# Two adaLN transformer blocks with convolution, windowed attention and gated feed-forward

A Trainium2 kernel in raw Bass, and a series of changes to it. Each change is traced through the code, then its result is given.

The kernel applies two conditioned transformer blocks to 256 rows of width 2048, held in `x`. The sync engine streams weights into a four-slot ring `raw`; the scalar engine copies each tile to `w_hi`, the Vector engine subtracts to form `w_lo`, and TensorE accumulates three products per tile in PSUM. Alongside, modulation weights pass through the two halves of `ada`, and the Vector engine folds them into `acc0` and `acc1` one unit at a time. Pool builds constants and a skewed position-bias table through DRAM. The SBUF buffers sit at fixed offsets and many share bytes across phases, so semaphores, such as `hi_ready`, `lo_ready`, `tile_used`, `ada_used` and `x_ready`, keep writers behind readers.

## The inputs

The reference program's inputs, by name, type and shape:

~~~text
x: float32 [1, 256, 2048]
c: float32 [1, 2048]
ada_w: float32 [1, 2048, 12288]
ada_b: float32 [1, 12288]
mix_pre_g: float32 [1, 2048]
mix_post_g: float32 [1, 2048]
w_in: float32 [1, 2048, 5120]
conv_w: float32 [1, 31, 1024]
conv_b: float32 [1, 1024]
conv_ln_g: float32 [1, 1024]
conv_ln_b: float32 [1, 1024]
w_out: float32 [1, 2048, 2048]
ffn_pre_g: float32 [1, 2048]
ffn_post_g: float32 [1, 2048]
w_gate: float32 [1, 2048, 5632]
w_up: float32 [1, 2048, 5632]
w_down: float32 [1, 5632, 2048]
c_2: float32 [1, 2048]
ctx_2: float32 [1, 256, 2048]
c_ctx_2: float32 [2048]
norm_mix_g_2: float32 [1, 2048]
norm_ffn_g_2: float32 [1, 2048]
w_ada_2: float32 [1, 2048, 12288]
b_ada_2: float32 [1, 12288]
na_w_qkv_2: float32 [1, 2048, 6144]
na_q_g_2: float32 [1, 128]
na_k_g_2: float32 [1, 128]
na_rpb_2: float32 [1, 16, 15, 31]
na_w_o_2: float32 [1, 2048, 2048]
gm_w_in_2: float32 [0, 2048, 8192]
gm_v_g_2: float32 [0, 4096]
gm_w_s_2: float32 [0, 16, 128, 128]
gm_b_s_2: float32 [0, 16, 128]
gm_w_out_2: float32 [0, 4096, 2048]
sc_w_in_2: float32 [0, 2048, 6144]
sc_conv_w_2: float32 [0, 3, 2048]
sc_w_out_2: float32 [0, 2048, 2048]
ffn_w_up_2: float32 [1, 2048, 11008]
ffn_conv_w_2: float32 [1, 3, 11008]
ffn_conv_b_2: float32 [1, 11008]
ffn_w_down_2: float32 [1, 5504, 2048]
~~~

## The kernel

This version passes the check below. Parts that the changes do not touch are left out, as marked.

~~~python
from contextlib import ExitStack
import concourse.bass as bass
from concourse import mybir
F32 = mybir.dt.float32
F32R = mybir.dt.float32r
ALU = mybir.AluOpType
ACT = mybir.ActivationFunctionType
AX = mybir.AxisListType.X
P = 128
D = 2048
KD = D // P
SEQ = 256
NT = SEQ // P
HD = 128
C = 512
GH = C // HD
TILE = 1024
RING = 4
CT = KD * C // TILE
H1 = 8
TAPS = 31
FF1 = 5632
FF2 = 5504
NCH = FF1 // C
TAILC = FF2 - (NCH - 1) * C
H2 = 16
GRID = 64
ROWS = SEQ // GRID
RPB_H, RPB_W = 15, 31
DR = 2 * ROWS - 1
LANES = 2 * GRID
NEG = -1e30
SCALE = float(HD) ** -0.5
RMS_EPS = 1e-6
LN_EPS = 1e-5
T_AG = 0
# ... lines 37 to 44 left out
T_END = T_DOWN2 + 2 * (FF2 // P)
UNITS = 2 * KD
(A_SH1, A_SC1, A_G1, A_SH2, A_SC2, A_G2, B_SH1, B_SC1, B_G1, B_SH2, B_SC2, B_G2) = range(12)
def program(nc, ins, out):
    ctx = ExitStack()
    with ctx:
        names = [0]
        base = -(-nc.sbuf_base // 64) * 64
        def at(name, shape, offset, dt=F32):
            return nc.alloc_sbuf_tensor_at(name, shape, dt, offset=base + offset)
        KB = 1024
        x = at("x", [P, NT, D], 0)
        tmp = at("tmp", [P, D], 16 * KB)
        nat_a = at("nat_a", [P, NT, C], 16 * KB)
        nat_b = at("nat_b", [P, NT, C], 20 * KB)
        prob = at("prob", [P, 2, C], 16 * KB)
        h_hi = at("h_hi", [P, KD, SEQ], 24 * KB, F32R)
        h_lo = at("h_lo", [P, KD, SEQ], 40 * KB, F32R)
        raw = at("raw", [P, RING, TILE], 56 * KB)
        w_hi = at("w_hi", [P, RING, TILE], 72 * KB, F32R)
        w_lo = at("w_lo", [P, RING, TILE], 88 * KB, F32R)
        ada = at("ada", [P, 2, TILE], 104 * KB)
        acc0 = at("acc0", [P, D], 112 * KB)
        acc1 = at("acc1", [P, D], 120 * KB)
        ff = at("ff", [P, 48, SEQ], 128 * KB)
        hc_hi = at("hc_hi", [P, KD, SEQ], 144 * KB, F32R)
        hc_lo = at("hc_lo", [P, KD, SEQ], 160 * KB, F32R)
        PADT = TAPS - 1 + SEQ
        u_pad = at("u_pad", [P, H1, PADT], 144 * KB)
        causal = at("causal", [P, NT, SEQ], 154 * KB)
        cvec = at("cvec", [P, 24 + H1 * TAPS], 156 * KB)
        mean1 = at("mean1", [P, P], 158 * KB)
        rstd_ln = at("rstd_ln", [P, SEQ], 159 * KB)
        st_vec = at("st_vec", [112, P], 128 * KB)
        st_c24 = at("st_c24", [24, P], 128 * KB + 512)
# ... lines 80 to 83 left out
        E = 176 * KB
# ... lines 85 to 101 left out
        vecs = at("vecs", [P, 112], S0 + 1024)
        cact = at("cact", [P, 48], S0 + 1472)
        fcw = at("fcw", [P, 4, 86], S0 + 1664)
        qg = at("qg", [P, HD], S0 + 3040)
# ... lines 106 to 109 left out
        eps_ln = at("eps_ln", [P, 1], S0 + 4992)
        assert base + S0 + 5024 <= nc.sbuf_usable_end
        ps = ctx.enter_context(nc.psum_tensor("ps", [P, 8, C], F32))
        table_d = nc.dram_tensor("rpb_table", (H2 * DR, GRID, LANES), F32, kind="Internal").ap()
        skew_d = nc.dram_tensor("rpb_skewed", (GRID, H2 * DR, GRID), F32, kind="Internal").ap()
        def sem(name):
            return ctx.enter_context(nc.semaphore(name))
        raw_landed = [sem(f"raw_landed{i}") for i in range(RING)]
        hi_ready = sem("hi_ready")
        lo_ready = sem("lo_ready")
        tile_used = sem("tile_used")
        ada_landed = [sem(f"ada_landed{i}") for i in range(2)]
        ada_used = sem("ada_used")
        acc_clear = sem("acc_clear")
        acc_bias = [sem(f"acc_bias{i}") for i in range(3)]
        vec_landed = sem("vec_landed")
        small_landed = sem("small_landed")
        x_landed = sem("x_landed")
        ctx_landed = sem("ctx_landed")
        post_landed = sem("post_landed")
        out_landed = sem("out_landed")
        const_ready = sem("const_ready")
        pool_step = sem("pool_step")
        table_landed = sem("table_landed")
        bias_landed = [sem(f"bias_landed{i}") for i in range(2)]
# ... lines 135 to 180 left out
        PER_GROUP = 2 * GH
        block = ctx.enter_context(nc.Block())
        @block.sync
        def _(sp):
            def tile_cols(T, j, w, j2, col, width=C):
                s = j % RING
                dst = raw[:, s, 0:2 * width].rearrange("p (k n) -> p k n", k=2)
                src = w.rearrange("(k p) n -> p k n", p=P)[:, 2 * j2:2 * j2 + 2, bass.ds(col, width)]
                sp.wait_ge(lo_ready, T + j + 1)
                sp.dma_start(dst, src).then_inc(raw_landed[s], 16)
            def tile_rows(T, j, w, row):
                s = j % RING
                src = w[bass.ds(row, P), j % 2 * TILE:(j % 2 + 1) * TILE]
                sp.wait_ge(lo_ready, T + j + 1)
                sp.dma_start(raw[:, s, :], src).then_inc(raw_landed[s], 16)
            def unit(w, sec, n, row, half):
                src = w[bass.ds(row, P), sec * D + half * TILE:sec * D + (half + 1) * TILE]
                sp.wait_ge(ada_used, n + 1)
                sp.dma_start(ada[:, half, :], src).then_inc(ada_landed[half], 16)
            def bias_row(n, which, b, sec):
                acc = (acc0, acc1, tmp)[which]
                sp.wait_ge(acc_clear, n)
                sp.dma_start(acc[0:1, :], b[0:1, sec * D:(sec + 1) * D]).then_inc(acc_bias[which], 16)
            w_in, w_out1, w_gate, w_up1, w_down1 = (ins[k][0] for k in ("w_in", "w_out", "w_gate", "w_up", "w_down"))
            w_qkv, w_o2, w_up2, w_down2 = (ins[k][0] for k in ("na_w_qkv_2", "na_w_o_2", "ffn_w_up_2", "ffn_w_down_2"))
            ada1, ada2 = ins["ada_w"][0], ins["w_ada_2"][0]
            b1, b2 = ins["ada_b"], ins["b_ada_2"]
            bias_row(1, 1, b1, 0)
            bias_row(2, 0, b1, 1)
            for sec in range(2):
                with sp.Fori(0, KD) as k:
                    for half in range(2):
                        unit(ada1, sec, k * 2 + (UNITS * sec + half), k * P, half)
            def ag(i, j):
                tile_cols(T_AG + 2 * CT * i, j, w_in, j % CT, (3 + j // CT) * H1 * HD + C * i)
            def qkv1(i, j):
                tile_cols(T_QKV1 + 3 * CT * i, j, w_in, j % CT, j // CT * H1 * HD + C * i)
            for j in range(3):
                ag(0, j)
            bias_row(3, 0, b1, 2)
            for i in range(2):
                for n in range(2 * CT):
                    j = n + 3
                    if j < 2 * CT:
                        ag(i, j)
                    elif i == 0:
                        ag(1, j - 2 * CT)
                    else:
                        qkv1(0, j - 2 * CT)
                    unit(ada1, 2, UNITS * 2 + 2 * CT * i + n, (KD // 2 * i + n // 2) * P, n % 2)
            bias_row(4, 1, b1, 3)
            for i in range(2):
                for n in range(3 * CT):
# ... lines 234 to 240 left out
                    if n < 2 * CT:
                        unit(ada1, 3, UNITS * 3 + 2 * CT * i + n, (KD // 2 * i + n // 2) * P, n % 2)
            def rows_pairs(T0, w, pairs, per_pair=0, sec=0, n0=0, ada_w=None, start=0):
                with sp.Fori(start, pairs) as i:
                    for j in range(4):
                        tile_rows(T0 + i * 4, j + 3, w, i * (2 * P) + (j + 3) // 2 * P)
                        if j < per_pair:
                            unit(ada_w, sec, n0 + i * per_pair + j, i * (per_pair // 2 * P) + j // 2 * P, j % 2)
            bias_row(5, 1, b1, 4)
            rows_pairs(T_OUT1, w_out1, KD // 2 - 1, 4, 4, UNITS * 4, ada1)
            def gate_up(T0, w_g, w_u, off):
                def one(i, j):
                    if j < CT:
                        tile_cols(T0 + CT + i * (2 * CT), j, w_u, j, off + i * C)
                    else:
                        tile_cols(T0 + CT + i * (2 * CT), j, w_g, j - CT, i * C + C)
                return one
# ... lines 258 to 272 left out
            for j in range(3):
                one(0, j)
            def ff1_loop(start, end, w, sec, n0):
                with sp.Fori(start, end) as i:
                    for n in range(2 * CT):
# ... lines 278 to 298 left out
            def qkv2(i, j):
                tile_cols(T_QKV2 + i * (3 * CT), j, w_qkv, j % CT, i * C + j // CT * D)
# ... lines 301 to 328 left out
            LASTP = NCH - 2
            TT = T_FF2 + CT + LASTP * 2 * CT
            def tail(j):
                if j < CT:
                    one(LASTP, j)
                elif j < 2 * CT:
                    tile_cols(TT, j, w_up2, j - CT, (NCH - 1) * C, TAILC)
                elif j < 3 * CT:
                    tile_cols(TT, j, w_up2, j - 2 * CT, FF2 + (NCH - 1) * C, TAILC)
# ... lines 338 to 342 left out
            LP = FF2 // P // 2 - 1
            for j in range(3, 6):
                tile_rows(T_DOWN2 + 4 * LP, j, w_down2, (2 * LP + j // 2) * P)
            for t in range(NT):
                sp.wait_ge(x_ready, 3 * NT + t + 1)
                sp.dma_start(out[0, t * P:(t + 1) * P, :], x[:, t, :]).then_inc(out_landed, 16)
            sp.wait_ge(out_landed, 16 * NT)
        @block.gpsimd
        def _(pool):
            steps = [0]
            def link(ins_):
                steps[0] += 1
                ins_.then_inc(pool_step, 1)
                pool.wait_ge(pool_step, steps[0])
            link(pool.memset(ident[:, :], 0.0))
            pool.memset(eps_rms[:, :], RMS_EPS)
            pool.memset(eps_ln[:, :], LN_EPS)
            pool.memset(ones[:, :], 1.0).then_inc(const_ready, 1)
            pool.affine_select(out=ident[:, :], in_=ident[:, :], compare_op=ALU.not_equal, fill=1.0, base=0,
                               pattern=[[-1, P]], channel_multiplier=1).then_inc(const_ready, 1)
            pool.memset(mean1[:, :], 1.0 / (H1 * HD)).then_inc(const_ready, 1)
            pool.memset(u_pad[:, :, :], 0.0).then_inc(const_ready, 1)
            link(pool.memset(causal[:, :, :], 0.0))
            pool.affine_select(out=causal[:, :, :], in_=causal[:, :, :], compare_op=ALU.is_ge, fill=NEG, base=0,
                               pattern=[[P, NT], [-1, SEQ]], channel_multiplier=1).then_inc(const_ready, 1)
            link(pool.memset(tab[:, :], 0.0))
            rpb = ins["na_rpb_2"][0]
            lo_dr, lane = RPB_H // 2 - (ROWS - 1), GRID - 1 - RPB_W // 2
            for h in range(H2):
                pool.dma_start(tab[h * DR:(h + 1) * DR, lane:lane + RPB_W],
                               rpb[h, lo_dr:lo_dr + DR, :]).then_inc(table_landed, 16)
            pool.wait_ge(table_landed, 16 * H2)
            pool.dma_start(table_d, tab[:, :].unsqueeze(1).broadcast_to([H2 * DR, GRID, LANES])).then_inc(table_landed, 16)
            pool.wait_ge(table_landed, 16 * (H2 + 1))
            pool.dma_start(skew_s[:, :, :], bass.AP(table_d.tensor, GRID - 1,
                                                          [[LANES - 1, GRID], [GRID * LANES, H2 * DR], [1, GRID]]))\
                .then_inc(table_landed, 16)
            pool.wait_ge(table_landed, 16 * (H2 + 2))
            W, WH = 16, 8
            v = skew_s[:, :, 0:GRID - W]
            link(pool.affine_select(out=v, in_=v, compare_op=ALU.is_ge, fill=NEG, base=WH,
                                    pattern=[[0, H2 * DR], [1, GRID - W]], channel_multiplier=-1))
            v = skew_s[:, :, W:GRID]
            link(pool.affine_select(out=v, in_=v, compare_op=ALU.is_gt, fill=NEG, base=WH - W,
                                    pattern=[[0, H2 * DR], [-1, GRID - W]], channel_multiplier=1))
            pool.dma_start(skew_d, skew_s[:, :, :]).then_inc(table_landed, 16)
            pool.wait_ge(table_landed, 16 * (H2 + 3))
            def unit_bias(i, u):
                c = u % 2
                pool.wait_ge(max_ready, i * PER_GROUP + (UNITS1 + u - 1))
                for r in range(2):
                    src = skew_d[:, bass.ds(i * (GH * DR) + (u // 2 * DR + ROWS - 1 - 2 * c - r), ROWS), :]
                    pool.dma_start(bias_t[r * GRID:(r + 1) * GRID, c, :],
                                   src.rearrange("p a b -> p (a b)")).then_inc(bias_landed[c], 16)
            with pool.Fori(0, 4) as i:
                for u in range(PER_GROUP):
                    unit_bias(i, u)
        @block.scalar
        def _(act):
            steps = [0]
            def link(ins_):
                steps[0] += 1
                ins_.then_inc(act_step, 1)
                act.wait_ge(act_step, steps[0])
            def hi(T, j):
                s = j % RING
                act.wait_ge(raw_landed[s], T * (16 // RING) + 16 * (j // RING + 1))
                act.wait_ge(tile_used, T + j + 1)
                act.activation(w_hi[:, s, :], raw[:, s, :], ACT.Copy).then_inc(hi_ready, 1)
            def chunk_wait(T, j):
                act.wait_ge(tile_used, T + (j + RING))
            act.wait_ge(const_ready, 1)
            rows = ("c", "c_2", "c_ctx_2", "mix_pre_g", "ffn_pre_g", "norm_mix_g_2", "norm_ffn_g_2")
            for n, name in enumerate(rows):
                v = ins[name]
                v = v.rearrange("(r n) -> r n", n=P) if len(v.shape) == 1 else v.rearrange("a (r n) -> (a r) n", n=P)
                act.dma_start(st_vec[KD * n:KD * (n + 1), :], v).then_inc(vec_landed, 16)
            act.dma_start(x[:, :, :], ins["x"][0].rearrange("(t p) d -> p t d", p=P)).then_inc(x_landed, 16)
            for n, name in enumerate(("conv_b", "conv_ln_g", "conv_ln_b")):
# ... lines 422 to 428 left out
            act.wait_ge(tr_done[0], 1)
            act.activation(cact[:, :], ps[:, 6, 0:48], ACT.Silu).then_inc(cact_ready, 1)
            act.activation(vecs[:, :], ps[:, 6, 0:112], ACT.Copy).then_inc(tr_free[0], 1)
            act.wait_ge(tr_done[1], 1)
# ... lines 433 to 438 left out
            def row_squares(n, src, hold=None):
                if hold is not None:
                    act.wait_ge(*hold)
                act.activation(junk[:, :], src, ACT.Square, accum_out=stat[:, 56 + n % 2:57 + n % 2]).then_inc(ss_ready, 1)
                act.wait_ge(ss_ready, n + 1)
                act.activation(stat[:, 58 + n % 2:59 + n % 2], stat[:, 56 + n % 2:57 + n % 2], ACT.Sqrt,
                               scale=1.0 / D, bias=eps_rms[:, :]).then_inc(std_ready, 1)
            def h_hi_parts(n0, dst):
                for n in range(4 * NT):
                    act.wait_ge(hf_ready, n0 + n + 1)
                    t, e = n // 4, n % 4
                    act.activation(dst[:, 4 * e:4 * e + 4, t * P:(t + 1) * P],
                                   h_f[:, n % 2, :].rearrange("p (k n) -> p k n", k=4), ACT.Copy).then_inc(hhi_ready, 1)
            act.wait_ge(x_landed, 16)
            for t in range(NT):
                row_squares(t, x[:, t, :])
            for j in range(3):
                hi(T_AG, j)
            h_hi_parts(0, h_hi)
            act.wait_ge(const_ready, 5)
            with act.Fori(0, 2) as i:
                T = T_AG + i * (2 * CT)
                for n in range(2 * CT):
                    hi(T, n + 3)
                chunk_wait(T, 2 * CT)
                for t in range(NT):
                    s = act.activation(nat_a[:, t, :], ps[:, 2 + t, :], ACT.Sigmoid)
                s.then_inc(pair_free[1], 1)
                for b in range(2):
                    act.wait_ge(tr_done[b], i + (M["u"] + 1))
                    act.activation(u_pad[:, bass.ds(i * GH + 2 * b, 2), TAPS - 1:PADT],
                                   ps[:, 6 + b, :].rearrange("p (g n) -> p g n", g=2), ACT.Copy).then_inc(tr_free[b], 1)
            def attention(U, Mb, nkt, head):
# ... lines 472 to 486 left out
            with act.Fori(0, 2) as i:
                T = T_QKV1 + i * (3 * CT)
                Mb = i * 6 + M["qkv1"]
                def evacuate(dst, b):
                    for t in range(NT):
                        s = act.activation(dst[:, t, :], ps[:, 2 * b + t, :], ACT.Copy)
                    s.then_inc(pair_free[b], 1)
                def transposed(dst, m_):
                    for b in range(2):
                        act.wait_ge(tr_done[b], m_ + 1)
                        act.activation(dst[:, 2 * b:2 * b + 2, 0:SEQ],
                                       ps[:, 6 + b, :].rearrange("p (g n) -> p g n", g=2), ACT.Copy).then_inc(tr_free[b], 1)
# ... lines 499 to 526 left out
            def stage_hi(F, k, src):
                act.activation(f_hi[:, k % 2, :], src, ACT.Copy).then_inc(fhi_ready, 1)
            def rows_phase(T0, F0, K):
                def one_k(k):
                    return ff[:, bass.ds(k, 1), :].rearrange("p o n -> p (o n)")
                act.wait_ge(tile_used, T0 + RING)
                stage_hi(F0, 0, one_k(0))
                with act.Fori(0, K // 2 - 1) as i:
                    T = T0 + i * 4
# ... lines 536 to 541 left out
                T = T0 + 4 * (K // 2 - 1)
# ... lines 543 to 551 left out
            def y_squares(n, Tend):
                act.wait_ge(tile_used, Tend + RING)
                for t in range(NT):
                    row_squares(n + t, ps[:, 4 * t:4 * t + 4, :].rearrange("p b n -> p (b n)"))
# ... lines 556 to 560 left out
            def gate_act():
                for t in range(NT):
                    s = act.activation(sig[:, t, :], ps[:, t, :], ACT.Silu)
                s.then_inc(pair_free[0], 1)
            def act_transposed(i):
                for b in range(2):
                    act.wait_ge(tr_done[b], i + (M["ffn1"] + 1))
                    act.activation(ff[:, bass.ds(i * GH + 2 * b, 2), :],
                                   ps[:, 6 + b, :].rearrange("p (g n) -> p g n", g=2), ACT.Copy).then_inc(tr_free[b], 1)
# ... lines 570 to 573 left out
            with act.Fori(0, NCH - 1) as i:
                T = T_FF1 + CT + i * (2 * CT)
# ... lines 576 to 581 left out
            T = T_FF1 + CT + (NCH - 1) * 2 * CT
# ... lines 583 to 599 left out
            with act.Fori(0, 4) as i:
                T = T_QKV2 + i * (3 * CT)
                Mb = i * 7 + M["qkv2"]
                SQ = i * 3 + 1
                def squares(b, n):
                    act.wait_ge(sq_read, SQ + n)
                    act.activation(p_t[:, :, :], ps[:, 2 * b:2 * b + 2, :], ACT.Square).then_inc(sq_ready, 1)
                    act.wait_ge(head_ss, i * 3 + (n + 1))
                    act.activation(stat[:, 16:24], stat[:, 8:16], ACT.Sqrt, scale=1.0 / HD,
                                   bias=eps_rms[:, :]).then_inc(head_std, 1)
                def transposed(dst, m_, at_):
                    for b in range(2):
                        act.wait_ge(tr_done[b], m_ + 1)
                        act.activation(dst[:, 2 * b:2 * b + 2, at_:at_ + SEQ],
                                       ps[:, 6 + b, :].rearrange("p (g n) -> p g n", g=2), ACT.Copy).then_inc(tr_free[b], 1)
# ... lines 615 to 641 left out
            def plain(dst, b):
                for t in range(NT):
                    s = act.activation(dst[:, t, :], ps[:, 2 * b + t, :], ACT.Copy)
                s.then_inc(pair_free[b], 1)
            def middle_tap(m_, col, groups, silu, CV):
                for b in range(2):
                    act.wait_ge(tr_done[b], m_ + 1)
                    for g in range(2 * b, min(2 * b + 2, groups)):
                        act.activation(conv_t[:, g, :], ps[:, 6 + b, g % 2 * SEQ:(g % 2 + 1) * SEQ], ACT.Identity,
                                       scale=fcw[:, 1, bass.ds(col + g, 1)],
                                       bias=fcw[:, 3, bass.ds(col + g, 1)]).then_inc(cv_ready, 1)
                if silu:
                    for b in range(2):
# ... lines 655 to 657 left out
            GC, UC = 0, FF2 // P
# ... lines 659 to 662 left out
            with act.Fori(0, NCH - 1) as i:
                T = T_FF2 + CT + i * (2 * CT)
# ... lines 665 to 672 left out
                for n in range(CT, 2 * CT):
                    if n == CT + 4:
                        middle_tap(m_ + 1, i * GH + UC, GH, False, 0)
                    hi(T, n + 3)
                chunk_wait(T, 2 * CT)
                plain(sig, 0)
            T = T_FF2 + CT + (NCH - 1) * 2 * CT
# ... lines 680 to 686 left out
            plain(act_n, 1)
            middle_tap(m_ + 1, GH * (NCH - 1) + UC, TAILC // P, False, 0)
            act.wait_ge(ff_ready, 2 * NCH + 1)
            rows_phase(T_DOWN2, F_DOWN2, FF2 // P)
        @block.vector
        def _(dve):
            steps = [0]
            def link(ins_, off=0):
                steps[0] += 1
                ins_.then_inc(dve_step, 1)
                dve.wait_ge(dve_step, off + steps[0])
            def lo(T, j):
                s = j % RING
                dve.wait_ge(hi_ready, T + (j + 1))
                dve.tensor_tensor(w_lo[:, s, :], raw[:, s, :], w_hi[:, s, :].bitcast(F32), ALU.subtract).then_inc(lo_ready, 1)
            def unit(n, k, half, vec, acc, then_ctx=None):
                dve.wait_ge(ada_landed[half], n * 8 + (16 - 8 * half))
                dve.wait_ge(ada_used, n + 1)
                a = acc[:, half * TILE:(half + 1) * TILE]
                ins_ = dve.scalar_tensor_tensor(out=a, in0=ada[:, half, :], scalar=cact[:, bass.ds(k + vec * KD, 1)],
                                                in1=a, op0=ALU.mult, op1=ALU.add)
                if then_ctx is not None:
                    a2 = then_ctx[:, half * TILE:(half + 1) * TILE]
                    ins_ = dve.scalar_tensor_tensor(out=a2, in0=ada[:, half, :], scalar=cact[:, bass.ds(k + 2 * KD, 1)],
                                                    in1=a2, op0=ALU.mult, op1=ALU.add)
                ins_.then_inc(ada_used, 1)
            def clear(acc):
                dve.memset(acc[:, :], 0.0).then_inc(acc_clear, 1)
            def shift_cols(M_, idx):
                for b in range(2):
                    dve.wait_ge(tr_done[b], M_ + 1)
                    dve.tensor_copy(cols[:, idx, 8 * b:8 * b + 8], ps[:, 6 + b, 0:8]).then_inc(tr_free[b], 1)
            def scale_cols(M_, idx, g):
                for b in range(2):
                    dve.wait_ge(tr_done[b], M_ + 1)
                    dve.scalar_tensor_tensor(out=cols[:, idx, 8 * b:8 * b + 8], in0=ps[:, 6 + b, 0:8], scalar=1.0,
                                             in1=vecs[:, g + 8 * b:g + 8 * b + 8], op0=ALU.add, op1=ALU.mult)\
                        .then_inc(tr_free[b], 1)
            def gate_rows(M_, post):
# ... lines 726 to 734 left out
            def rows_rstd(n):
                dve.wait_ge(std_ready, n + 1)
                r = stat[:, 60 + n % 2:61 + n % 2]
                link(dve.reciprocal(r, stat[:, 58 + n % 2:59 + n % 2]))
                return r
            def normalise(n, src):
                r = rows_rstd(n)
                dve.tensor_scalar(tmp[:, :], src, r, None, ALU.mult).then_inc(xn_ready, 1)
            def modulate(n0, M_, idx, dst, t):
                for e in range(4):
# ... lines 745 to 749 left out
                    dve.tensor_tensor(fv, ps[:, 6 + b, :].rearrange("p (k n) -> p k n", k=4),
                                      cols[:, idx, 4 * e:4 * e + 4].unsqueeze(2).to_broadcast([P, 4, P]), ALU.mult)\
                        .then_inc(tr_free[b], 1)
                    dve.wait_ge(tr_free[b], M_ + e // 2 + 1)
                    dve.tensor_tensor(fv, fv, cols[:, idx + 1, 4 * e:4 * e + 4].unsqueeze(2).to_broadcast([P, 4, P]),
                                      ALU.add).then_inc(hf_ready, 1)
                    dve.wait_ge(hhi_ready, n + 1)
                    d = dst[:, 4 * e:4 * e + 4, t * P:(t + 1) * P]
                    s = (h_hi if dst is h_lo else hc_hi)[:, 4 * e:4 * e + 4, t * P:(t + 1) * P]
                    dve.tensor_tensor(d, fv, s.bitcast(F32), ALU.subtract).then_inc(hlo_ready, 1)
            clear(acc1)
            clear(acc0)
            dve.wait_ge(cact_ready, 1)
            normalise(0, x[:, 0, :])
            for sec, acc in ((0, acc1), (1, acc0)):
                dve.wait_ge(acc_bias[1 - sec], 16)
                with dve.Fori(0, KD) as k:
                    for half in range(2):
                        unit(k * 2 + (UNITS * sec + half), k, half, 0, acc)
            shift_cols(M["a_sh1"], 1)
            scale_cols(M["a_sc1"], 0, 48)
            dve.wait_ge(tr_free[1], M["a_sc1"] + 1)
            clear(acc0)
            for t in range(NT):
                if t:
                    dve.wait_ge(xn_ready, 1)
                    dve.wait_ge(tr_done[1], M["x1"] + 2)
                    normalise(1, x[:, 1, :])
                if t == 0:
                    for j in range(3):
                        lo(T_AG, j)
                modulate(4 * t, M["x1"] + 2 * t, 0, h_lo, t)
            dve.wait_ge(acc_bias[0], 32)
            with dve.Fori(0, 2) as i:
                T = T_AG + i * (2 * CT)
                for n in range(2 * CT):
                    lo(T, n + 3)
                    unit(i * (2 * CT) + (UNITS * 2 + n), i * (KD // 2) + n // 2, n % 2, 0, acc0)
                dve.wait_ge(pair_free[1], i + 2)
                for t in range(NT):
                    s = dve.tensor_tensor(nat_b[:, t, :], ps[:, t, :], nat_a[:, t, :], ALU.mult)
                s.then_inc(pair_free[0], 1)
            clear(acc1)
            def softmax(U, nkt, bias, landed):
                for n in range(PER_GROUP + 1):
                    if n < PER_GROUP:
# ... lines 796 to 804 left out
                        link(dve.tensor_reduce(stat[:, 2 + b:3 + b], pr, AX, ALU.max), off[0])
                        dve.tensor_scalar(stat[:, b:b + 1], stat[:, 2 + b:3 + b], -1.0, None, ALU.mult).then_inc(max_ready, 1)
                    if n >= 1:
                        b = (n - 1) % 2
                        dve.wait_ge(exp_ready, U + n)
                        link(dve.reciprocal(stat[:, 6 + b:7 + b], stat[:, 4 + b:5 + b]), off[0])
                        pr = prob[:, b, 0:nkt * P]
                        dve.tensor_scalar(pr, pr, stat[:, 6 + b:7 + b], None, ALU.mult).then_inc(p_ready, 1)
            off = [0]
            TAP_OPS = GH * TAPS
            dve.wait_ge(const_ready, 5)
            dve.wait_ge(acc_bias[1], 32)
            for i in range(2):
                T = T_QKV1 + i * (3 * CT)
# ... lines 819 to 844 left out
            link(dve.reciprocal(rstd_ln[:, :], rstd_ln[:, :]))
            dve.tensor_tensor(cv, cv, rstd_ln[:, :].unsqueeze(1).to_broadcast([P, H1, SEQ]), ALU.mult).then_inc(ln_ready, 1)
            dve.wait_ge(post_landed, 16)
            gate_rows(M["a_g1"], True)
# ... lines 849 to 851 left out
            def stage_lo(F, k, src):
                dve.wait_ge(fhi_ready, F + 1)
                dve.tensor_tensor(f_lo[:, k % 2, :], src, f_hi[:, k % 2, :].bitcast(F32), ALU.subtract).then_inc(flo_ready, 1)
            def rows_pair(T, F, k0, units, last=False):
                def one_k(k):
                    return ff[:, bass.ds(k, 1), :].rearrange("p o n -> p (o n)")
                lo(T, 3)
                units(0)
                stage_lo(F + 1, 1, one_k(k0 + 1))
                lo(T, 4)
                units(1)
                lo(T, 5)
                units(2)
                if not last:
                    stage_lo(F + 2, 0, one_k(k0 + 2))
                lo(T, 6)
                units(3)
            def rows_first(F0):
                stage_lo(F0, 0, ff[:, 0, :])
# ... lines 871 to 876 left out
            rows_pair(T_OUT1 + 4 * i, F_OUT1 + 2 * i, 2 * i,
                      lambda j: unit(4 * i + UNITS * 4 + j, 2 * i + j // 2, j % 2, 0, acc1), last=True)
            def update(done, norm, n=0):
                for t in range(NT):
                    y = ps[:, 4 * t:4 * t + 4, :].rearrange("p b n -> p (b n)")
                    if t:
                        dve.wait_ge(x_ready, done + t)
                    if norm:
                        r = rows_rstd(n + t)
                        link(dve.scalar_tensor_tensor(out=scr[:, :], in0=y, scalar=r, in1=acc0[:, :],
                                                      op0=ALU.mult, op1=ALU.mult))
                    else:
                        link(dve.tensor_tensor(scr[:, :], y, acc0[:, :], ALU.mult))
                    xt = x[:, t, :]
                    dve.tensor_tensor(xt, xt, scr[:, :], ALU.add).then_inc(x_ready, 1)
            update(0, True, 2)
            dve.wait_ge(x_ready, NT)
            scale_cols(M["a_sc2"], 2, 64)
            def new_h(n, M_, idx, hf0, xr):
                for t in range(NT):
                    if t:
                        dve.wait_ge(tr_done[1], M_ + 2)
                    normalise(n + t, x[:, t, :])
                    modulate(hf0 + 4 * t, M_ + 2 * t, idx, h_lo, t)
            new_h(4, M["x2"], 2, 8, 0)
            def gate_up_1(start, end, units):
                with dve.Fori(start, end) as i:
                    T = T_FF1 + CT + i * (2 * CT)
# ... lines 905 to 911 left out
            def up_act(i):
                dve.wait_ge(tile_used, T_FF1 + 2 * CT + RING + i * (2 * CT))
                dve.wait_ge(pair_free[0], i + (USE0["gate1"] + 2))
                for t in range(NT):
                    s = dve.tensor_tensor(act_n[:, t, :], ps[:, 2 + t, :], sig[:, t, :], ALU.mult)
                s.then_inc(pair_free[1], 1)
# ... lines 918 to 921 left out
            def u_g2(i, n):
                if n % 2 == 0:
                    u = n // 2
                    unit(i * 8 + (UNITS * 5 + u), i * 4 + u // 2, u % 2, 0, acc0)
# ... lines 926 to 930 left out
            def u_sh1(i, n):
                if n % 2 == 0:
                    u = n // 2
                    unit(i * 8 + (UNITS * 6 + u - 32), i * 4 + (u // 2 - 16), u % 2, 1, acc1, tmp)
            gate_up_1(4, 8, u_sh1)
            gate_up_1(8, NCH - 1, lambda i, n: None)
            T = T_FF1 + CT + (NCH - 1) * 2 * CT
# ... lines 938 to 972 left out
            with dve.Fori(0, 4) as i:
                T = T_QKV2 + i * (3 * CT)
                S = 3 + 3 * PER_GROUP
# ... lines 976 to 994 left out
                def steps_of(n0):
                    for n in range(n0, n0 + CT):
                        lo(T, n + 3)
                        if n < 2 * CT:
                            which = n // 2 % 2
                            unit(i * 16 + (UNITS * 8 + n), i * 4 + n // 4, n % 2, 1, (acc0, acc1)[which])
                steps_of(0)
                head_norm(nat_a, 2, 0, qg)
# ... lines 1003 to 1010 left out
            off[0] = 0
            gate_rows(M["b_g1"], False)
            shift_cols(M["b_sh2"], 9)
            clear(acc1)
            dve.wait_ge(acc_bias[1], 112)
            rows_first(F_OUT2)
            with dve.Fori(0, KD // 2 - 1) as i:
                rows_pair(T_OUT2 + i * 4, F_OUT2 + i * 2, i * 2,
                          lambda j: unit(i * 4 + (UNITS * 10 + j), i * 2 + j // 2, j % 2, 1, acc1))
            i = KD // 2 - 1
            rows_pair(T_OUT2 + 4 * i, F_OUT2 + 2 * i, 2 * i,
                      lambda j: unit(4 * i + UNITS * 10 + j, 2 * i + j // 2, j % 2, 1, acc1), last=True)
            dve.wait_ge(tile_used, T_FF2 + RING)
            update(2 * NT, False)
            dve.wait_ge(x_ready, 3 * NT)
            scale_cols(M["b_sc2"], 8, 96)
            new_h(12, M["x7"], 8, 32, 0)
            clear(acc0)
            for n in range(CT):
                lo(T_FF2, n + 3)
            dve.wait_ge(acc_bias[0], 80)
            dve.tensor_copy(stat[:, 62:63], stat[:, 63:64]).then_inc(ff_ready, 1)
            def outer_taps(m_, col, groups, CV):
                for b in range(2):
                    gs = range(2 * b, min(2 * b + 2, groups))
                    dve.wait_ge(cv_ready, CV + gs[-1] + 1)
                    for g in gs:
                        z = ps[:, 6 + b, g % 2 * SEQ:(g % 2 + 1) * SEQ]
                        y = conv_t[:, g, 1:SEQ]
                        s = dve.scalar_tensor_tensor(out=y, in0=z[:, 0:SEQ - 1], scalar=fcw[:, 0, bass.ds(col + g, 1)],
                                                     in1=y, op0=ALU.mult, op1=ALU.add)
                    link(s, off[0])
                    for g in gs:
                        z = ps[:, 6 + b, g % 2 * SEQ:(g % 2 + 1) * SEQ]
                        y = conv_t[:, g, 0:SEQ - 1]
                        s = dve.scalar_tensor_tensor(out=y, in0=z[:, 1:SEQ], scalar=fcw[:, 2, bass.ds(col + g, 1)],
                                                     in1=y, op0=ALU.mult, op1=ALU.add)
                    s.then_inc(tr_free[b], 1)
            def times_gate(m_, i, groups):
                for b in range(2):
                    n = min(2, groups - 2 * b)
                    dve.wait_ge(tr_free[b], m_ + 1)
                    dve.wait_ge(sig_ready, i * 2 + (b + 1))
                    dve.tensor_tensor(ff[:, bass.ds(i * GH + 2 * b, n), :], conv_t[:, 2 * b:2 * b + n, :],
                                      gate_t[:, 2 * b:2 * b + n, :], ALU.mult).then_inc(ff_ready, 1)
            def gate_up_2(start, end, units):
                S = 4
                with dve.Fori(start, end) as i:
                    off[0] = (i - start) * S
                    before = steps[0]
                    T = T_FF2 + CT + i * (2 * CT)
# ... lines 1062 to 1076 left out
            def u_g2b(i, n):
                if n % 2 == 0:
                    u = n // 2
                    unit(i * 8 + (UNITS * 11 + u), i * 4 + u // 2, u % 2, 1, acc0)
            gate_up_2(0, 4, u_g2b)
            gate_up_2(4, NCH - 1, lambda i, n: None)
            i = NCH - 1
            T = T_FF2 + CT + i * 2 * CT
# ... lines 1085 to 1090 left out
            times_gate(m_ + 1, i, TAILC // P)
            gate_rows(M["b_g2"], False)
            K = FF2 // P
            dve.wait_ge(ff_ready, 2 * NCH + 1)
            rows_first(F_DOWN2)
            with dve.Fori(0, K // 2 - 1) as i:
                rows_pair(T_DOWN2 + i * 4, F_DOWN2 + i * 2, i * 2, none)
            i = K // 2 - 1
            lo(T_DOWN2 + 4 * i, 3)
            stage_lo(F_DOWN2 + 2 * i + 1, 1, ff[:, 2 * i + 1, :])
            lo(T_DOWN2 + 4 * i, 4)
            lo(T_DOWN2 + 4 * i, 5)
            stage_lo(F_DOWN2 + 2 * i + 2, 0, ff[:, 2 * i + 2, :])
            dve.wait_ge(tile_used, T_END + RING)
            update(3 * NT, False)
        @block.tensor
        def _(pe):
            pe.sem_inc(lo_ready, RING)
            pe.sem_inc(tile_used, RING)
            pe.sem_inc(ada_used, 2)
            for s in pair_free:
                pe.sem_inc(s, 1)
            def bank_free(b, m_):
                if not (isinstance(m_, int) and m_ == 0):
                    pe.wait_ge(tr_free[b], m_)
            def chunk(T, j0, targets, width=C, middle=None):
                for j in range(CT):
# ... lines 1118 to 1121 left out
                    for (hi_, lo_, pair, use) in targets:
                        if j == 0:
                            pe.wait_ge(pair_free[pair], use + 1)
                        for kk in range(2):
# ... lines 1126 to 1128 left out
                            for t in range(NT):
                                o = ps[:, 2 * pair + t, 0:width]
                                a = slice(t * P, (t + 1) * P)
                                pe.matmul(o, hi_[:, k, a], wh, start=(k == 0), stop=False)
                                pe.matmul(o, hi_[:, k, a], wl, start=False, stop=False)
                                mm = pe.matmul(o, lo_[:, k, a], wh, start=False, stop=(k == KD - 1))
                    mm.then_inc(tile_used, 1)
            def to_columns(src, m_, groups=GH):
                for b in range(2):
# ... lines 1138 to 1142 left out
                    mm.then_inc(tr_done[b], 1)
            def sum_columns(acc, m_):
                for b in range(2):
                    bank_free(b, m_)
# ... lines 1147 to 1151 left out
            def sum_rows(m_):
                for c in range(4):
                    b = c % 2
                    bank_free(b, m_ + c // 2)
                    pe.matmul(ps[:, 6 + b, :], ones[:, :], acc0[:, c * C:(c + 1) * C], start=True, stop=True)\
                        .then_inc(tr_done[b], 1)
# ... lines 1158 to 1168 left out
            pe.wait_ge(const_ready, 2)
            pe.wait_ge(vec_landed, 16 * 7)
            pe.transpose(ps[:, 6, 0:112], st_vec[:, :], ident[0:112, 0:112]).then_inc(tr_done[0], 1)
            pe.wait_ge(small_landed, 16 * 8)
# ... lines 1173 to 1182 left out
            pe.transpose(ps[:, 7, 0:86], st_fc[:, 3, :], ident[0:86, 0:86]).then_inc(tr_done[1], 1)
            pe.wait_ge(ada_used, 2 + UNITS)
            sum_columns(acc1, M["a_sh1"])
            pe.wait_ge(ada_used, 2 + 2 * UNITS)
            sum_columns(acc0, M["a_sc1"])
            for t in range(NT):
                transpose_rows(M["x1"] + 2 * t, t + 1)
            pe.wait_ge(hlo_ready, 8)
            with pe.Fori(0, 2) as i:
                T = T_AG + i * (2 * CT)
# ... lines 1193 to 1224 left out
            with pe.Fori(0, 2) as i:
                T = T_QKV1 + i * (3 * CT)
                Mb = i * 6 + M["qkv1"]
                chunk(T, 0, [(*lat, 2, i + USE2["q1"])])
                def q_columns():
                    pe.wait_ge(pair_free[2], i + (USE2["q1"] + 2))
                    to_columns(nat_a, Mb)
                def k_columns():
                    pe.wait_ge(pair_free[0], i + (USE0["k1"] + 2))
                    to_columns(nat_b, Mb + 1)
                def v_written():
                    pe.wait_ge(pair_free[1], i + (USE1["v1"] + 2))
# ... lines 1237 to 1248 left out
            mm.then_inc(tr_done[1], 1)
            pe.wait_ge(ada_used, 2 + 4 * UNITS)
            sum_rows(M["a_g1"])
            sum_columns(acc1, M["a_sh2"])
            def row_tile(T, k, F, first, last):
                pe.wait_ge(flo_ready, F + 1)
                for half in range(2):
                    s = (2 * k + half) % RING
                    pe.wait_ge(lo_ready, T + (half + 1 + RING))
                    for t in range(NT):
                        a = slice(t * P, (t + 1) * P)
# ... lines 1260 to 1285 left out
            with pe.Fori(0, NCH - 1) as i:
                T = T_FF1 + CT + i * (2 * CT)
                def act_columns():
                    pe.wait_ge(pair_free[1], i + (USE1["up1"] + 2))
                    to_columns(act_n, i + M["ffn1"])
# ... lines 1291 to 1307 left out
            with pe.Fori(0, 4) as i:
                T = T_QKV2 + i * (3 * CT)
                Mb = i * 7 + M["qkv2"]
                def q_columns():
                    pe.wait_ge(pair_free[2], i * 2 + (USE2["qkv2"] + 2))
                    to_columns(nat_a, Mb)
                def k_columns():
                    pe.wait_ge(pair_free[0], i * 2 + (USE0["qkv2"] + 2))
                    to_columns(nat_b, Mb + 1)
                    pe.wait_ge(pair_free[1], i + (USE1["kc2"] + 2))
                    to_columns(nat_a, Mb + 2)
                def v_written():
                    pe.wait_ge(pair_free[2], i * 2 + (USE2["qkv2"] + 3))
                    pe.wait_ge(pair_free[0], i * 2 + (USE0["qkv2"] + 3))
# ... lines 1322 to 1335 left out
            def gate_columns(i, groups=GH):
                pe.wait_ge(pair_free[0], i + (USE0["gate2"] + 2))
                to_columns(sig, i * 2 + M["ffn2"], groups)
            def up_columns(i, groups=GH):
                pe.wait_ge(pair_free[1], i + (USE1["up2"] + 2))
                to_columns(act_n, i * 2 + (M["ffn2"] + 1), groups)
            with pe.Fori(0, NCH - 2) as i:
                T = T_FF2 + CT + i * (2 * CT)
# ... lines 1344 to 1346 left out
            T = T_FF2 + CT + i * 2 * CT
# ... lines 1348 to 1354 left out
_INS = ["x", "c", "ada_w", "ada_b", "mix_pre_g", "mix_post_g", "w_in", "conv_w", "conv_b", "conv_ln_g", "conv_ln_b",
# ... lines 1356 to 1358 left out
def kernel(**inputs):
# ... lines 1360 to 1364 left out
    for name in _INS:
        a = np.ascontiguousarray(inputs[name])
        arrays[f"in_{name}"] = a
        ins[name] = nc.dram_tensor(f"in_{name}", a.shape, mybir.dt.from_np(a.dtype), kind="ExternalInput").ap()
    out = nc.dram_tensor("out", (1, SEQ, D), F32, kind="ExternalOutput").ap()
# ... lines 1370 to 1373 left out
~~~

## The check

Each version is built for the chip and then run in the instruction-level simulator with its race detector on. The run must end, and the outputs must be finite and agree with the reference within bounds. A version can fail by a data race (a PSUM bank conflict among them), a semaphore race, a deadlock, NaN or inf, wrong values, a read of memory that it has not written, or a refusal by the build. The simulator fills memory that was never written with NaN and refuses most reads of bytes that still belong to an earlier tile.

## Change 1, to the kernel above

~~~diff
--- before.py
+++ after.py
@@ -64,6 +64,7 @@
         w_hi = at("w_hi", [P, RING, TILE], 72 * KB, F32R)
         w_lo = at("w_lo", [P, RING, TILE], 88 * KB, F32R)
         ada = at("ada", [P, 2, TILE], 104 * KB)
+        start = at("start", [P, 4, D], 80 * KB)
         acc0 = at("acc0", [P, D], 112 * KB)
         acc1 = at("acc1", [P, D], 120 * KB)
         ff = at("ff", [P, 48, SEQ], 128 * KB)
@@ -119,6 +120,7 @@
         lo_ready = sem("lo_ready")
         tile_used = sem("tile_used")
         ada_landed = [sem(f"ada_landed{i}") for i in range(2)]
+        start_landed = [sem(f"start_landed{i}") for i in range(4)]
         ada_used = sem("ada_used")
         acc_clear = sem("acc_clear")
         acc_bias = [sem(f"acc_bias{i}") for i in range(3)]
@@ -207,10 +209,17 @@
             b1, b2 = ins["ada_b"], ins["b_ada_2"]
             bias_row(1, 1, b1, 0)
             bias_row(2, 0, b1, 1)
+            def start_rows(sec, i, s):
+                sp.dma_start(start[:, s, :], ada1[bass.ds(i * (4 * P) + s * P, P), sec * D:(sec + 1) * D])\
+                    .then_inc(start_landed[s], 16)
+            sp.wait_ge(vec_landed, 16 * 7)
+            for s in range(4):
+                start_rows(0, 0, s)
             for sec in range(2):
-                with sp.Fori(0, KD) as k:
-                    for half in range(2):
-                        unit(ada1, sec, k * 2 + (UNITS * sec + half), k * P, half)
+                with sp.Fori(1 - sec, KD // 4) as i:
+                    for s in range(4):
+                        sp.wait_ge(ada_used, i * 8 + (UNITS * sec + 2 * s - 4))
+                        start_rows(sec, i, s)
             def ag(i, j):
                 tile_cols(T_AG + 2 * CT * i, j, w_in, j % CT, (3 + j // CT) * H1 * HD + C * i)
             def qkv1(i, j):
@@ -367,6 +376,7 @@
                                pattern=[[P, NT], [-1, SEQ]], channel_multiplier=1).then_inc(const_ready, 1)
             link(pool.memset(tab[:, :], 0.0))
             rpb = ins["na_rpb_2"][0]
+            pool.wait_ge(ada_used, 2 + 2 * UNITS)
             lo_dr, lane = RPB_H // 2 - (ROWS - 1), GRID - 1 - RPB_W // 2
             for h in range(H2):
                 pool.dma_start(tab[h * DR:(h + 1) * DR, lane:lane + RPB_W],
@@ -453,6 +463,8 @@
             for t in range(NT):
                 row_squares(t, x[:, t, :])
             for j in range(3):
+                if j == 2:
+                    act.wait_ge(ada_used, 2 + 2 * UNITS)
                 hi(T_AG, j)
             h_hi_parts(0, h_hi)
             act.wait_ge(const_ready, 5)
@@ -700,7 +712,7 @@
                 dve.wait_ge(hi_ready, T + (j + 1))
                 dve.tensor_tensor(w_lo[:, s, :], raw[:, s, :], w_hi[:, s, :].bitcast(F32), ALU.subtract).then_inc(lo_ready, 1)
             def unit(n, k, half, vec, acc, then_ctx=None):
-                dve.wait_ge(ada_landed[half], n * 8 + (16 - 8 * half))
+                dve.wait_ge(ada_landed[half], n * 8 + (16 - 8 * half - 16 * UNITS))
                 dve.wait_ge(ada_used, n + 1)
                 a = acc[:, half * TILE:(half + 1) * TILE]
                 ins_ = dve.scalar_tensor_tensor(out=a, in0=ada[:, half, :], scalar=cact[:, bass.ds(k + vec * KD, 1)],
@@ -763,9 +775,12 @@
             normalise(0, x[:, 0, :])
             for sec, acc in ((0, acc1), (1, acc0)):
                 dve.wait_ge(acc_bias[1 - sec], 16)
-                with dve.Fori(0, KD) as k:
-                    for half in range(2):
-                        unit(k * 2 + (UNITS * sec + half), k, half, 0, acc)
+                with dve.Fori(0, KD // 4) as i:
+                    for s in range(4):
+                        dve.wait_ge(start_landed[s], i * 16 + (16 * (4 * sec + 1)))
+                        dve.wait_ge(ada_used, i * 8 + (UNITS * sec + 2 * s + 2))
+                        dve.scalar_tensor_tensor(out=acc[:, :], in0=start[:, s, :], scalar=cact[:, bass.ds(i * 4 + s, 1)],
+                                                 in1=acc[:, :], op0=ALU.mult, op1=ALU.add).then_inc(ada_used, 2)
             shift_cols(M["a_sh1"], 1)
             scale_cols(M["a_sc1"], 0, 48)
             dve.wait_ge(tr_free[1], M["a_sc1"] + 1)
~~~

The change loads the first two sections of `ada1` as full rows into a four-slot `start` buffer, adds `start_landed`, and adjusts the related waits. Two things are to be checked: whether every write to `w_hi`, `w_lo` or `ada` bytes under `start` follows the last read of that `start` slot, and whether the shifted `ada_landed` threshold in `unit` matches the loads still issued.

`start` spans 80–112 KB in four 8 KB slots: slot 0 is `w_hi` slots 2 and 3, slots 1 and 2 are all of `w_lo`, slot 3 is `ada`. `pe.sem_inc(ada_used, 2)` and 32 row updates of 2 each bring `ada_used` to 66 = `2 + 2 * UNITS`. The scalar engine waits for 66 before `hi(T_AG, 2)`, and its two earlier tiles end at 80 KB. On the Vector engine row 31 waits for 64, so rows 0 to 30 have finished when it issues; row 31 reads slot 3 only, and every `lo` stands behind it. The first `ada` load, `n = 64`, waits for 65, which steps of 2 reach only at 66. Each overwrite by another buffer therefore follows the last read, and a refill of slot `s` waits for `8 * i + 32 * sec + 2 * s - 4`, the count reached once the row four earlier is done.

In `unit`, `n = 64` with half 0 gives 512 + 16 - 512 = 16, and `n = 65` with half 1 gives 520 + 8 - 512 = 16. The 64 skipped units were 32 loads per half, 32 × 16 = 512 = `16 * UNITS`. The first load of each half yields exactly 16, so the threshold matches.

Verdict: it passes the check.

Result: the version passed the check.

## Change 2, on top of change 1

~~~diff
--- before.py
+++ after.py
@@ -463,8 +463,6 @@
             for t in range(NT):
                 row_squares(t, x[:, t, :])
             for j in range(3):
-                if j == 2:
-                    act.wait_ge(ada_used, 2 + 2 * UNITS)
                 hi(T_AG, j)
             h_hi_parts(0, h_hi)
             act.wait_ge(const_ready, 5)
~~~

The change removes the scalar engine's wait on `ada_used` before `hi(T_AG, 2)`. Two things are to be checked: whether the last read of `start` slot 0 is ordered before `hi(T_AG, 2)` writes slot 2 of `w_hi`, and whether `hi(T_AG, 0)` and `hi(T_AG, 1)` write only bytes of `w_hi` that lie outside `start`.

`start` slot 0 lies at 80–88 KB, and slot 2 of `w_hi` at 80–84 KB. Slot 0 is last read by the Vector engine in section 1 with `i = 3`, `s = 0`: row 28 of 0 to 31, whose completion lifts `ada_used` from 58 to 60. `hi(T_AG, 2)` now waits for `raw_landed[2]` at 16 and `tile_used` at 3, and `pe.sem_inc(tile_used, RING)` already gave 4. The raw tile is issued by the sync engine after its last `start_rows`, which waited for 24 + 32 + 6 - 4 = 58. That count proves rows 0 to 27 finished, and nothing about row 28.

The Trainium skill's architecture overview says engines run in parallel and synchronize only through semaphores. The scalar engine may therefore write 80–84 KB while row 28 still reads the same bytes as `start` slot 0.

`hi(T_AG, 0)` and `hi(T_AG, 1)` write 72–76 and 76–80 KB, below `start`, so those two are clean. The write of `w_hi` slot 2 races with the read of `start`.

Verdict: it fails with a data race.

Result: the version failed with a data race.

~~~text
RaceCondition: Single-core race (core 0)
WRITE(w_hi_57) without proper synchronization with prior op READ(start_60) which is DVE instruction #33, but this WRITE is only synchronized with DVE instructions through #32.
Prior Instruction I-4428 : DVE TensorScalarPtr out=[dt.float32@acc0_61_set:[[2048, 128], [1, 2048]]] in=[dt.float32@start_60_set:[[8192, 128], [1, 2048]], dt.float32@cact_94_set:R[DVE_tmp_4433][[48, 128], [1, 1]], dt.float32@acc0_61_set:[[2048, 128], [1, 2048]]] op0=AluOpType.mult reverse0=False op1=AluOpType.add reverse1=False apply_transpose=False is_tensor_scalar_addr=False is_scalar_tensor_tensor=True is_tensor_tensor_scan=False negate_second_output=False  update:S[ada_used]+=2
[cut]
~~~

## Change 3, on top of change 1

~~~diff
--- before.py
+++ after.py
@@ -376,7 +376,6 @@
                                pattern=[[P, NT], [-1, SEQ]], channel_multiplier=1).then_inc(const_ready, 1)
             link(pool.memset(tab[:, :], 0.0))
             rpb = ins["na_rpb_2"][0]
-            pool.wait_ge(ada_used, 2 + 2 * UNITS)
             lo_dr, lane = RPB_H // 2 - (ROWS - 1), GRID - 1 - RPB_W // 2
             for h in range(H2):
                 pool.dma_start(tab[h * DR:(h + 1) * DR, lane:lane + RPB_W],
~~~

The change removes the Pool engine's wait on `ada_used` before the DMAs that fill `tab`. Two things are to be checked: whether `tab` and `skew_s` share no bytes with `start` or any other buffer live during the first two `ada1` sections, and whether `table_landed` and `pool_step` order every step of the table build.

`start` covers 80–112 KB, exactly the bytes of `w_hi` slots 2 and 3, `w_lo` and `ada`. Without the wait, the Pool stream equals that of the kernel above, where Pool builds the table waiting only for `pool_step` and `table_landed`. There `unit` fills `ada` after waits on `ada_used`, `hi` writes `w_hi` after `raw_landed` and `tile_used`, and `lo` writes `w_lo` after `hi_ready`. A byte of `tab` or `skew_s` inside 80–112 KB would be an unordered pair already in that kernel, which is given as meeting the check. The two buffers therefore lie outside `start`; Pool names none of `x`, `tmp`, `acc0` and `acc1`, and an overlap with their bytes would likewise be unordered in that kernel.

The `tab` memset is linked at `pool_step` 3. Sixteen DMAs into `tab` are awaited at 256, the write of `table_d` at 272, the skewed read into `skew_s` at 288. Both `affine_select` steps are linked, at 4 and 5, and the store to `skew_d` is awaited at 304 before `unit_bias` reads it. Every step has its own completed wait.

Verdict: it passes the check.

Result: the version passed the check.

## Change 4, to the kernel above

~~~diff
--- before.py
+++ after.py
@@ -1021,7 +1021,7 @@
             rows_pair(T_OUT2 + 4 * i, F_OUT2 + 2 * i, 2 * i,
                       lambda j: unit(4 * i + UNITS * 10 + j, 2 * i + j // 2, j % 2, 1, acc1), last=True)
             dve.wait_ge(tile_used, T_FF2 + RING)
-            update(2 * NT, False)
+            update(0, False)
             dve.wait_ge(x_ready, 3 * NT)
             scale_cols(M["b_sc2"], 8, 96)
             new_h(12, M["x7"], 8, 32, 0)
@@ -1102,7 +1102,7 @@
             lo(T_DOWN2 + 4 * i, 5)
             stage_lo(F_DOWN2 + 2 * i + 2, 0, ff[:, 2 * i + 2, :])
             dve.wait_ge(tile_used, T_END + RING)
-            update(3 * NT, False)
+            update(0, False)
         @block.tensor
         def _(pe):
             pe.sem_inc(lo_ready, RING)
~~~

The change passes 0 in place of `2 * NT` and `3 * NT` as `done` in the last two calls of `update`, lowering the `x_ready` threshold inside them. Two things are to be checked: whether the second pass's write of `scr` is ordered after the first pass's add has read it, and whether later waits on `x_ready` still match the increments made.

In `update`, each pass multiplies into `scr` under `link`, then adds `scr` into `x[:, t, :]` with `.then_inc(x_ready, 1)`. The `link` of pass 0 covers the multiply, not the add; in these two calls pass 0's add is awaited ahead of pass 1's multiply solely by `dve.wait_ge(x_ready, done + t)` at `t = 1`. With `done` as `2 * NT` that threshold is 5. With 0 it is 1, and `update(0, True, 2)` alone had already raised `x_ready` to 2. The wait passes at once, so pass 1's multiply can write `scr` while pass 0's add still reads it. The Trainium skill's VectorE page says the DRAIN between two operations is no data-visibility fence, so queue order supplies no completion here.

Each call still makes two increments, so `dve.wait_ge(x_ready, 3 * NT)` and the sync engine's waits for 7 and 8 keep their counts. That place holds.

The last call carries the same fault, with threshold 1 where 7 stood. The call after `dve.wait_ge(tile_used, T_FF2 + RING)` comes earlier in the stream, so its unordered write of `scr` is met first.

Verdict: it fails with a data race.

Result: the version failed with a data race.

~~~text
RaceCondition: Single-core race (core 0)
WRITE(scr_81) without proper synchronization with prior op READ(scr_81) which is DVE instruction #1839, but this WRITE is only synchronized with DVE instructions through #1838.
Prior Instruction I-7252 : DVE TensorTensor wait:S[dve_step]>=174 out=[dt.float32@x_49_set:[[4096, 128], [1, 2048]]] in=[dt.float32@x_49_set:[[4096, 128], [1, 2048]], dt.float32@scr_81_set:[[2048, 128], [1, 2048]]] op=AluOpType.add  update:S[x_ready]++1
Current Instruction I-7254 : DVE TensorTensor wait:S[x_ready]>=1 out=[dt.float32@scr_81_set:[[2048, 128], [1, 2048]]] in=[dt.float32@ps_set+2048:[[4096, 128], [1, 2048]], dt.float32@acc0_60_set:[[2048, 128], [1, 2048]]] op=AluOpType.mult  update:S[dve_step]++1
~~~

## Change 5, to the kernel above

~~~diff
--- before.py
+++ after.py
@@ -1102,7 +1102,7 @@
             lo(T_DOWN2 + 4 * i, 5)
             stage_lo(F_DOWN2 + 2 * i + 2, 0, ff[:, 2 * i + 2, :])
             dve.wait_ge(tile_used, T_END + RING)
-            update(3 * NT, False)
+            update(0, False)
         @block.tensor
         def _(pe):
             pe.sem_inc(lo_ready, RING)
~~~

The change passes 0 in place of `3 * NT` as `done` in the final call of `update`, lowering the `x_ready` threshold inside it. Two things are to be checked: whether the sync engine's waits on `x_ready` still hold each store to `out` until its half of `x` is final, and whether the second pass's write of `scr` is ordered after the first pass's add reads it.

The sync engine stores half `t` of `x` after `sp.wait_ge(x_ready, 3 * NT + t + 1)`, that is 7 and 8. The preceding call ended at 6, the count awaited by `dve.wait_ge(x_ready, 3 * NT)`, and the final call still makes two increments, one on each add into `x[:, t, :]`. These waits do not use `done`, so the stores keep their thresholds.

`scr` is one buffer used by both passes. At `t = 0` the linked multiply fills it and the add reads it, raising `x_ready` to 7 on completion. At `t = 1` the multiply writes `scr` again behind `dve.wait_ge(x_ready, done + t)`. That threshold was 7; with `done` 0 it is 1, which the count of 6 already exceeds. The `link` of pass 0 waited for its multiply, not for its add.

Both instructions are on the Vector engine, and the Trainium skill's VectorE page denies that the DRAIN between them is a data-visibility fence. Pass 1's write of `scr` therefore has no completed read of pass 0 before it, and the two race.

Verdict: it fails with a data race.

Result: the version failed with a data race.

~~~text
RaceCondition: Single-core race (core 0)
WRITE(scr_81) without proper synchronization with prior op READ(scr_81) which is DVE instruction #2407, but this WRITE is only synchronized with DVE instructions through #2406.
Prior Instruction I-8031 : DVE TensorTensor wait:S[dve_step]>=222 out=[dt.float32@x_49_set:[[4096, 128], [1, 2048]]] in=[dt.float32@x_49_set:[[4096, 128], [1, 2048]], dt.float32@scr_81_set:[[2048, 128], [1, 2048]]] op=AluOpType.add  update:S[x_ready]++1
Current Instruction I-8033 : DVE TensorTensor wait:S[x_ready]>=1 out=[dt.float32@scr_81_set:[[2048, 128], [1, 2048]]] in=[dt.float32@ps_set+2048:[[4096, 128], [1, 2048]], dt.float32@acc0_60_set:[[2048, 128], [1, 2048]]] op=AluOpType.mult  update:S[dve_step]++1
~~~
